# A change to a kernel

A Trainium2 kernel in raw Bass. Each change is traced through the code before it is run; then its result is given, and at the end why.

## The inputs

From the reference program:

~~~python
D_MODEL = 1024
BATCH = 1
SEQ = 1024
DEPTH = 1
DEC_BATCH = 8
DEC_SEQ = 1
PAST_LEN = 2048
PAGE_SIZE = 128
HEADS_A = 16
KV_HEADS_A = 4
GROUP_A = HEADS_A // KV_HEADS_A
HEAD_DIM_A = D_MODEL // HEADS_A
WINDOW = 128
HEADS_B = 4
DK_B = D_MODEL // 2 // HEADS_B
DV_B = D_MODEL // HEADS_B
GATE_RANK = 16
GATE_TEMP = 16.0
GLA_CHUNK = 64
PEER_HEADS = 8
N_KEYS = 128
N_EXPERTS = N_KEYS * N_KEYS
PEER_TOPK = 16
PEER_DKEY = 256
PEER_DHALF = PEER_DKEY // 2
PEER_BLOCK = 256
EPS = 1e-6
COLS = (HEADS_A * HEAD_DIM_A, KV_HEADS_A * HEAD_DIM_A, KV_HEADS_A * HEAD_DIM_A,
        HEADS_B * DK_B, HEADS_B * DK_B, HEADS_B * DV_B, HEADS_B * DV_B,
        GATE_RANK, D_MODEL, D_MODEL)
IN_COLS = sum(COLS)
kernel_name = "hybrid_swa_gla_peer_step"
_drawn_inputs = setup_inputs
def setup_inputs(seed: int = 0) -> dict:
    key = jax.random.key(seed)
    ks = jax.random.split(key, 20)
    f32 = jnp.float32
    nrm = lambda k, shape, scale: jax.random.normal(k, shape, f32) * scale
    return {
        "x_prompt": nrm(ks[0], (BATCH, SEQ, D_MODEL), 1.0),
        "x_sample": nrm(ks[1], (DEC_BATCH, DEC_SEQ, D_MODEL), 1.0),
        "cache_k_win": nrm(ks[2], (DEPTH, DEC_BATCH, WINDOW, KV_HEADS_A, HEAD_DIM_A), 1.0),
        "cache_v_win": nrm(ks[3], (DEPTH, DEC_BATCH, WINDOW, KV_HEADS_A, HEAD_DIM_A), 1.0),
        "state_gla": nrm(ks[4], (DEPTH, DEC_BATCH, HEADS_B, DK_B, DV_B), 1.0),
        "norm1_g": 1.0 + nrm(ks[5], (DEPTH, D_MODEL), 0.05),
        "w_in": nrm(ks[6], (DEPTH, D_MODEL, IN_COLS), D_MODEL ** -0.5),
        "w_gla_gate": nrm(ks[7], (DEPTH, GATE_RANK, HEADS_B * DK_B), GATE_RANK ** -0.5),
        "b_gla_gate": nrm(ks[8], (DEPTH, HEADS_B * DK_B), 0.1),
        "attn_sinks": nrm(ks[9], (DEPTH, HEADS_A), 0.5),
        "gla_norm_g": 1.0 + nrm(ks[10], (DEPTH, DV_B), 0.05),
        "w_out": nrm(ks[11], (DEPTH, D_MODEL, D_MODEL), D_MODEL ** -0.5),
        "norm2_g": 1.0 + nrm(ks[12], (DEPTH, D_MODEL), 0.05),
        "peer_wq": nrm(ks[13], (DEPTH, D_MODEL, PEER_HEADS * PEER_DKEY), D_MODEL ** -0.5),
        "peer_subkeys": nrm(ks[14], (DEPTH, PEER_HEADS, 2, N_KEYS, PEER_DHALF), PEER_DHALF ** -0.5),
        "peer_u": nrm(ks[15], (DEPTH, N_EXPERTS, D_MODEL), D_MODEL ** -0.5),
        "peer_v": nrm(ks[16], (DEPTH, N_EXPERTS, D_MODEL), 0.5),
        "final_norm_g": 1.0 + nrm(ks[17], (D_MODEL,), 0.05),
    }
def setup_inputs(seed=0):
    import zlib
    import numpy as np
    out = dict(_drawn_inputs(seed))
    spreads = {}
    factors = {}
    for name, (base, spread) in spreads.items():
        noise = np.random.default_rng([zlib.crc32(name.encode()), seed]).standard_normal(out[name].shape)
        drawn = base * np.exp(spread * noise) if base else spread * noise
        out[name] = __import__('jax').numpy.asarray(drawn.astype(out[name].dtype))
    for name, factor in factors.items():
        out[name] = (out[name] * factor).astype(out[name].dtype)
    return out
~~~

## The kernel

This version passes the check below. Parts that the changes do not touch are left out, as marked.

~~~python
# ... lines 1 to 3 stand in the diff
from contextlib import ExitStack
P = 128
D = 1024
KC = D // P
SEQ = 1024
NS = 8
TILES = SEQ // P
CHUNKS = 2
TC = TILES // CHUNKS
CT = TC * P
ST = TC
HA, KVH, HD, W = 16, 4, 64, 128
HB, DK, DV = 4, 128, 256
RANK = 16
GATE_TEMP = 16.0
EPS = 1e-6
PH, NK, TOPK = 8, 128, 16
NE = NK * NK
PAIRS = PH * TOPK
HC = 2 * PH
UC = 256
# ... lines 25 to 32 left out
SLOTS = 16
GROUPS = PAIRS // SLOTS
USES = TC * GROUPS + TC * 2 * GROUPS
ROUTE_GAPS = TC * 9 + TC + 1
# ... lines 37 to 44 stand in the diff
C_IOTA = C_MASK + 8 * 128
C_DIST_S = C_IOTA + 16
C_SLOPE_S = C_DIST_S + 128
# ... lines 48 to 66 left out
class Signal:
    def __init__(self, sem, keys):
        self.sem, self.keys, self.n = sem, {k: i + 1 for i, k in enumerate(keys)}, 0
    def at(self, key):
        return self.keys[key]
    def did(self, key):
        self.n += 1
        assert self.keys[key] == self.n, (key, self.keys[key], self.n)
        return 1
def tiles_of(c):
    return [(t, P) for t in range(TC)] + ([(ST, NS)] if c == 0 else [])
def pair_jobs(c):
    return [(0, 2, P), (2, 2, P)] + ([(ST, 1, NS)] if c == 0 else [])
def psum_jobs():
    jobs = []
    for c in range(CHUNKS):
# ... lines 83 to 103 left out
        if c == 0:
            jobs.append((("gateS",), "dve"))
        for n in range(2 * HB):
# ... lines 107 to 117 stand in the diff
                jobs += [(("vB", b, g), "dve") for g in range(2)]
        for kind, eng in (("rb", "dve"), ("gb", "act")):
            for u in range(4):
                jobs += tm(kind, u, eng)
        for t, _ in tiles_of(c):
            jobs += [(("uT", c, t, g), "act") for g in range(2)]
        for u in range(4):
# ... lines 125 to 132 stand in the diff
def sample_accumulations():
    return [("fmS",), ("ogS",), ("qS",)]
def build(nc, a, o):
# ... lines 136 to 139 left out
    with ctx:
        def sb(name, shape, dt=fp32):
            return ctx.enter_context(nc.sbuf_tensor(name, shape, dt))
        def sem(name):
            return ctx.enter_context(nc.semaphore(name))
# ... lines 145 to 147 left out
        arena = sb("arena", [P, 25 * 256])
        kaT = sb("kaT", [P, 2, P + CT])
        va = sb("va", [P, 1 + TC, KVH * HD])
        qbT = sb("qbT", [P, HB, CT])
        kbT = sb("kbT", [P, HB, CT])
        bTb = sb("bTb", [P, HB * CT])
        wring = sb("wring", [P, WR, KC, UC])
        Pbb = sb("Pbb", [P, 2 * 4 * 256])
# ... lines 156 to 161 stand in the diff
        picks = sb("picks", [P, 2, TILES, PAIRS])
        early_dots = sb("early_dots", [P, TC * PAIRS])
        gateS = sb("gateS", [NS, PAIRS])
        eidS = sb("eidS", [NS, PAIRS])
# ... lines 166 to 172 left out
        nTs = sb("nTs", [P, KC, NS])
# ... lines 174 to 197 left out
        ident = cst[:, C_ID:C_ID + P]
# ... lines 199 to 205 left out
        oa = big[:, 5 * D:10 * D].rearrange("p (t d) -> p t d", t=5)
        vog = big[:, 10 * D:15 * D].rearrange("p (t d) -> p t d", t=5)
        s0 = [big[:, 15 * D:16 * D].rearrange("p (h d) -> p h d", h=HB),
              Pbb[:, 0:D].rearrange("p (h d) -> p h d", h=HB)]
        nT = nTb[:, :].rearrange("p (k t) -> p k t", k=KC)
        qaT = arena[:, 0:8 * CT].rearrange("p (b t) -> p b t", b=8)
# ... lines 212 to 218 stand in the diff
        qh = arena[:, 5 * D:5 * D + 2 * CT].rearrange("p (n t) -> p n t", n=2)
        tmp = arena[:, 0:CT].rearrange("p (t n) -> p t n", t=TC)
        bT = bTb[:, :].rearrange("p (h t) -> p h t", h=HB)
        kTs = bTb[:, :].rearrange("p (q b s) -> p q b s", q=2, b=NS)
        keysT = bTb[:, :].rearrange("p (q n) -> p q n", q=HC)
# ... lines 224 to 226 left out
        sig = Pbb[:, D:2 * D].rearrange("p (n i c) -> p n i c", n=2, i=2)
# ... lines 228 to 235 left out
        bank = [ctx.enter_context(nc.psum_tensor(f"bank{i}", [P, 512], fp32)) for i in range(8)]
        RING = 6
        jobs = psum_jobs()
        full = Signal(sem("full"), [k for k, _ in jobs])
# ... lines 240 to 242 left out
        acc_full = Signal(sem("acc_full"), [("fmS",), ("qS",)])
        acc_free = Signal(sem("acc_free"), sample_accumulations())
        def B(key):
            return bank[number[key] % RING]
        def room(pe, key):
            n = number[key] - RING
            if n >= 0:
                before = jobs[n][0]
                pe.wait_ge(evac[owner[before]].sem, evac[owner[before]].at(before))
            return B(key)
        def emptied(eng, key):
            eng.wait_ge(evac[owner[key]].sem, evac[owner[key]].at(key))
# ... lines 255 to 257 left out
        CC = range(CHUNKS)
# ... lines 259 to 282 left out
        NG = 2 * HB
        gk = [(c, n) for c in CC for n in range(NG)]
        d_ready = Signal(sem("d_ready"), gk)
        e_ready = Signal(sem("e_ready"), gk)
        q_ready = Signal(sem("q_ready"), gk)
        k_ready = Signal(sem("k_ready"), gk)
        sc_ready = Signal(sem("sc_ready"), [(c, n, j) for c, n in gk for j in range(2)])
        s0a = Signal(sem("s0a"), range(NS))
        s0n = Signal(sem("s0n"), range(NS))
        ogb = Signal(sem("ogb"), range(NS))
        fmz = sem("fmz")
        knew = sem("knew")
        gates_k = [(k, c, u, p[0]) for c in CC for k in ("ga", "rb", "gb") for u in range(4) for p in pair_jobs(c)]
        sig_ready = Signal(sem("sig_ready"), gates_k)
# ... lines 297 to 303 stand in the diff
        n2_ready = Signal(sem("n2_ready"), both)
        n2_all = Signal(sem("n2_all"), [*CC])
        qS_ready = sem("qS_ready")
        sv_ready = Signal(sem("sv_ready"), [*CC])
        ex_ready = Signal(sem("ex_ready"), [*CC])
        picked = Signal(sem("picked"), both)
        routed = Signal(sem("routed"), [*CC])
        outs = Signal(sem("outs"), ["kSn", "kwin", "state"])
        gate_used = {k: i for i, k in enumerate(gates_k)}
# ... lines 313 to 317 left out
        ring = [big[:, r * D:(r + 1) * D] for r in range(SLOTS)]
        n2t, ht = nTb[:, 0:D], nTb[:, D:2 * D]
        acc = [nTb[:, 2 * D:3 * D], nTb[:, 3 * D:4 * D]]
        diag = [arena[:, k * P:(k + 1) * P] for k in range(SLOTS // 2)]
        gfb = arena[:, D:2 * D]
        dots, act_g, wgt = (arena[:, 2 * D + i * P:2 * D + (i + 1) * P] for i in range(3))
# ... lines 324 to 326 left out
        ix = sb("ix", [P, 2, SLOTS], u32)
        dg = sb("dg", [P, SLOTS])
        zero = arena[:, 2 * D + 3 * P:2 * D + 5 * P].bitcast(bf16)
        ixS = sb("ixS", [P, NS], u32)
        gT = sb("gT", [P, NS])
# ... lines 332 to 347 left out
        gathered = [sem(f"gathered{r}") for r in range(SLOTS)]
        slot_used = [sem(f"slot_used{r}") for r in range(SLOTS)]
        d_n2, d_h, d_gf, d_y = sem("d_n2"), sem("d_h"), sem("d_gf"), sem("d_y")
        n2_used, h_used = sem("n2_used"), sem("h_used")
        dots_ready, act_ready, wgt_ready = sem("dots_ready"), sem("act_ready"), sem("wgt_ready")
# ... lines 353 to 356 left out
        sx = {k: sem("sx_" + k) for k in ("T", "ix", "n2b", "dot", "gelu", "w", "v", "y", "rms", "out")}
# ... lines 358 to 361 left out
        def use(first, tile, phase, i, b):
            if first == 0:
                return tile * GROUPS + b + i * 2
            return tile * (2 * GROUPS) + (TC * GROUPS + phase * GROUPS + b) + i * 2
        def experts_pool(pool):
# ... lines 367 to 372 left out
            for first in (0, TC):
                if first:
                    pool.wait_ge(picked.sem, picked.at((CHUNKS - 1, TC - 1)))
                with pool.Fori(0, TC) as tile:
                    for phase in ((1,) if first == 0 else (0, 1)):
                        table = a["u"] if phase == 0 else a["v"]
                        with pool.Fori(0, GROUPS // 2) as i:
                            for b in range(2):
                                k = tile * PAIRS + i * (2 * SLOTS) + (first * PAIRS + b * SLOTS)
                                nc.gpsimd.tensor_copy(ix[:, b, :], eidx_f[:, bass.ds(k, SLOTS)]).then_inc(ix_ready, 1)
                                hold(pool, "pool", ix_ready, use(first, tile, phase, i, b) + 1)
                                for r in range(SLOTS):
                                    hold(pool, "pool", slot_used[r], use(first, tile, phase, i, b) + 1)
# ... lines 386 to 395 stand in the diff
                    .then_inc(gathered[r], 16)
            pool.wait_ge(d_out, 16 * N_OUT)
            for i in range(2):
                pool.wait_ge(d_st[i], 16 * (NS // 2))
        def experts_sp(sp):
            sp.wait_ge(evac["dve"].sem, evac["dve"].at(("s", CHUNKS - 1, HC - 1)))
# ... lines 402 to 422 left out
        def experts_dve(dve):
            v = nc.vector
            TT, STT = v.tensor_tensor, v.scalar_tensor_tensor
# ... lines 426 to 443 left out
            def sums(first, tile):
                dve.sem_inc(dots_ready, 1)
                v.memset(acc[0], 0.0)
                v.memset(acc[1], 0.0)
                dve.drain()
                dve.wait_ge(act_ready, tile + (first + 1))
# ... lines 450 to 463 stand in the diff
                dve.wait_ge(d_h, tile * 16 + (first * 16 + 16))
                TT(ysum, ysum, ht, ALU.add)
                dve.drain()
                dve.sem_inc(h_used, 1)
                dve.wait_ge(v_done, tile + (first + 1))
# ... lines 469 to 472 left out
                dve.sem_inc(y_sum, 1)
                dve.wait_ge(y_rms, tile + (first + 1))
                v.reciprocal(fs[:, 1:2], fs[:, 1:2])
                dve.drain()
                dve.wait_ge(y_free, tile + (first + 1))
                STT(yout, ysum, fs[:, 1:2], gfb, ALU.mult, ALU.mult).then_inc(y_out, 1)
# ... lines 479 to 496 stand in the diff
                    n = 2 * t + g
                    dve.wait_ge(sx["n2b"], n + 1)
                    x = ring[t][:, g * 512:(g + 1) * 512]
                    v.tensor_tensor_reduce(out=x, in0=x, in1=bank[1 + n % 4][:, :], scale=1.0, scalar=0.0, op0=ALU.mult, op1=ALU.add,
                                           accum_out=dS[:, t, g:g + 1]).then_inc(sx["dot"], 1)
# ... lines 502 to 521 left out
        def experts_act(act, route_exp):
            A = nc.scalar.activation
# ... lines 524 to 542 left out
            act.wait_ge(sx["dot"], 2 * NS + 1)
            A(aT[:, :], aT[:, :], ACT.Gelu).then_inc(sx["gelu"], 1)
            act.wait_ge(sx["y"], 1)
            A(ysq[0:NS, :], ysum[0:NS, :], ACT.Square, accum_out=fs[0:NS, 0:1])
            act.drain()
# ... lines 548 to 553 stand in the diff
                    pe.wait_ge(wgt_ready, tile + (first + 1))
                    for g in range(2):
                        mm(bank[6 + g][:, :], zero[:, 0:P], zero[:, :], start=True, stop=False)
                    with pe.Fori(0, GROUPS // 2) as i:
                        for b in range(2):
                            for k in range(SLOTS // 2):
# ... lines 560 to 562 left out
                                pe.wait_ge(gathered[r], use(first, tile, 1, i, b) * 16 + 16)
                                for g in range(2):
                                    last = mm(bank[6 + g][:, :], diag[k], ring[r][:, g * 512:(g + 1) * 512], start=False, stop=False)
                                last.then_inc(slot_used[r], 1)
# ... lines 567 to 574 stand in the diff
                    n = 2 * t + g
                    if n >= 4:
                        pe.wait_ge(sx["dot"], n - 3)
                    mm(bank[1 + n % 4][:, :], ident[0:NS, t:t + 1].broadcast_to((NS, P)), n2t[0:NS, g * 512:(g + 1) * 512],
                       start=True, stop=True).then_inc(sx["n2b"], 1)
# ... lines 580 to 589 left out
        def sample_attention_pe(pe):
            mm, tr = nc.tensor.matmul, nc.tensor.transpose
# ... lines 592 to 645 left out
        def sample_attention_dve(dve):
            v = nc.vector
            TT, TS, STT = v.tensor_tensor, v.tensor_scalar, v.scalar_tensor_tensor
# ... lines 649 to 695 left out
            dve.sem_inc(acc_free.sem, acc_free.did(("ogS",)))
        def route_tile(dve, c, t, R, gap=lambda: None):
# ... lines 698 to 795 left out
        def _(pool):
# ... lines 797 to 807 left out
            def ga_gate(c, u, p):
                p0, n, R = p
                key = ("ga", c, u, p0)
                pool.wait_ge(sig_ready.sem, sig_ready.at(key))
                x = oa[0:R, p0:p0 + n, u * UC:(u + 1) * UC]
                g.tensor_tensor(x, x, sig[0:R, gate_used[key] % 2, 0:n, :], ALU.mult).then_inc(sig_used.sem, sig_used.did(key))
            issued = [0]
            def early(to):
                while issued[0] < to:
                    e = issued[0]
                    t, k = e // PAIRS, e % PAIRS
                    if e == 0:
                        pool.wait_ge(d_scr[0], 64)
                        pool.wait_ge(d_st[0], 16 * (NS // 2))
                        pool.wait_ge(full.sem, full.at(("n2T", 0, ST, 1)))
                    if k == 0:
                        pool.wait_ge(picked.sem, picked.at((0, t)))
                    if k == ES:
                        pool.dma_start(n2e, o["n2"][t * P:(t + 1) * P, :].rearrange("p (a d) -> p a d", a=2)).then_inc(d_n2e, 16)
                    if e >= ES:
                        pool.wait_ge(early_used[e % ES], e // ES)
                    pool.indirect_dma_start(out=eslots[e % ES].rearrange("p a d -> p (a d)"), out_offset=None, in_=a["u"],
                                            in_offset=bass.IndirectOffsetOnAxis(ap=eidx[:, t, k:k + 1], axis=0))\
                        .then_inc(early_in[e % ES], 16)
                    issued[0] += 1
            def early_before(*point):
                early(min(early_at[point] + ES, TC * PAIRS))
            for c in CC:
# ... lines 836 to 844 left out
                for n in range(NG):
                    h, hf = n // 2, n % 2
                    if c:
                        early_before("gla", n, 0)
                    pool.wait_ge(e_ready.sem, e_ready.at((c, n)))
# ... lines 850 to 861 stand in the diff
                        if b == 0:
                            pool.wait_ge(sc_ready.sem, sc_ready.at((0, NG - 1, 1)))
# ... lines 864 to 879 left out
                    pool.wait_ge(outs.sem, outs.at("state"))
                    pool.dma_start(o["sp"].rearrange("h p d -> p h d"), state[:, :, :]).then_inc(d_out, 16)
                for u in range(4):
                    for p0, n, R in pair_jobs(c):
# ... lines 884 to 888 left out
                        g.tensor_tensor(x, x, sig[0:R, gate_used[key] % 2, 0:n, :], ALU.mult).then_inc(sig_used.sem, sig_used.did(key))
                        pool.wait_ge(sig_used.sem, sig_used.at(key))
                        gl = glag[0:R, :].rearrange("p (i d) -> p i d", i=1).broadcast_to((R, n, DV))
                        g.tensor_tensor(x, x, gl, ALU.mult).then_inc(gl_mul.sem, gl_mul.did(key))
                for u in range(4):
# ... lines 894 to 907 stand in the diff
                    early_before("n2", 0)
                pool.wait_ge(h_ready.sem, h_ready.at(c))
# ... lines 910 to 920 left out
        def _(pe):
            mm, tr = nc.tensor.matmul, nc.tensor.transpose
            def weights(c, kind, u):
                n = c * NU + UNITS.index((kind, u))
                pe.wait_ge(d_w[n % WR], 16 * (n // WR + 1))
                return wring[:, n % WR, :, :]
            def token_major(c, kind, u, p, lhs, lhs_s):
                p0, n, R = p
                w = wring[:, (c * NU + UNITS.index((kind, u))) % WR, :, :]
                key = (kind, c, u, p0)
                ps = room(pe, key)
                for i in range(n):
                    for k in range(KC):
                        x = lhs_s[:, k, :] if R == NS else lhs[:, k, (p0 + i) * P:(p0 + i + 1) * P]
                        last = mm(ps[0:R, i * UC:(i + 1) * UC], x, w[:, k, :], start=(k == 0), stop=(k == KC - 1))
                last.then_inc(full.sem, full.did(key))
                return last
# ... lines 938 to 948 left out
            for c in CC:
# ... lines 950 to 983 left out
                            last.then_inc(full.sem, full.did(("S", c, n, g)))
# ... lines 985 to 1024 left out
                    last.then_inc(full.sem, full.did(("gateS",)))
                emptied(pe, ("vb", c, 3, 2))
                for n in range(NG):
                    h, hf = n // 2, n % 2
                    pe.wait_ge(q_ready.sem, q_ready.at((c, n)))
                    pe.wait_ge(k_ready.sem, k_ready.at((c, n)))
                    for j in range(2):
                        col = slice(j * P, (j + 1) * P)
                        tok = slice((2 * hf + j) * P, (2 * hf + j + 1) * P)
                        for g in range(2):
# ... lines 1035 to 1038 left out
                                last = mm(ps[:, i * P:(i + 1) * P], kk, qq, start=True, stop=True)
                            last.then_inc(full.sem, full.did(("L", c, n, j, g)))
                    ps = room(pe, ("kdT", c, n))
# ... lines 1042 to 1052 stand in the diff
                        v = vog[:, t, h * DV:(h + 1) * DV]
                        ps = room(pe, ("og", c, n, j))
                        mm(ps[:, 0:DV], scTm(pe, c, n, j), v, start=True, stop=False)
                        if (n, j) != (0, 0):
                            before = (c, n, j - 1) if j else (c, n - 1, 1)
                            emptied(pe, ("st", *before))
                        mm(ps[:, 0:DV], Qd[:, 0, j * P:(j + 1) * P], state[:, h, :], start=False, stop=True)\
                            .then_inc(full.sem, full.did(("og", c, n, j)))
# ... lines 1061 to 1066 stand in the diff
                    for u in range(4):
# ... lines 1068 to 1074 stand in the diff
                    emptied(pe, ("uT", c, t, 1))
                for u in range(4):
                    unit(c, "wo", u)
                for t, R in tiles_of(c):
                    pe.wait_ge(n2_ready.sem, n2_ready.at((c, t)))
                    for g in range(2):
                        turn(("n2T", c, t, g), oa, t, R, g)
# ... lines 1082 to 1107 stand in the diff
                        ps = room(pe, ("sR", g))
                        for i in range(4):
                            last = mm(ps[0:NS, i * P:(i + 1) * P], qSs[:, 4 * g + i, :], keysT[:, 4 * g + i, :], start=True, stop=True)
                        last.then_inc(full.sem, full.did(("sR", g)))
            experts_pe(pe)
        @block.scalar
        def _(act):
            A = nc.scalar.activation
# ... lines 1116 to 1127 left out
            def sigmoid(kind, c, u, p):
                p0, n, R = p
                key = (kind, c, u, p0)
                ps = filled(act, key)
                s = gate_used[key]
                if s >= 2:
                    before = gates_k[s - 2]
                    act.wait_ge(sig_used.sem, sig_used.at(before))
                x = A(sig[0:R, s % 2, 0:n, :], ps[0:R, 0:n * UC].rearrange("p (i c) -> p i c", i=n), ACT.Sigmoid)
                x.then_inc(sig_ready.sem, sig_ready.did(key))
                if kind != "rb":
                    act.wait_ge(sig_ready.sem, sig_ready.at(key))
                    act.sem_inc(evac["act"].sem, evac["act"].did(key))
# ... lines 1141 to 1148 left out
            for c in CC:
# ... lines 1150 to 1225 left out
                A(Tt, Tt, ACT.Ln, bias=1.0).then_inc(t_ready.sem, t_ready.did(c))
                if c == 0:
# ... lines 1228 to 1256 stand in the diff
                        act.wait_ge(d_s0[b % 2], 16 * (b // 2 + 1))
                        for h in range(HB):
                            last = A(s0[b % 2][:, h, :], s0[b % 2][:, h, :], ACT.Copy, scale=aS[:, h, b:b + 1])
                        act.drain()
                        act.sem_inc(s0a.sem, s0a.did(b))
                    act.wait_ge(acc_free.sem, acc_free.at(("ogS",)))
# ... lines 1263 to 1288 left out
        def _(dve):
            v = nc.vector
            TT, TS, STT = v.tensor_tensor, v.tensor_scalar, v.scalar_tensor_tensor
            def done(x, key):
                return x.then_inc(evac["dve"].sem, evac["dve"].did(key))
# ... lines 1294 to 1296 left out
            def early(*point):
                k = len(points)
                points.append(point)
                assert EARLY[k][0] == point or EARLY[k][0] == point + (k,)
                products(EARLY[k][1])
# ... lines 1302 to 1314 left out
            for c in CC:
# ... lines 1316 to 1347 left out
                for n in range(NQ + 2):
                    if n < NQ:
                        t, q, s = n // 4, n % 4, n % 4
                        for g in range(2):
                            key = ("S", c, n, g)
                            ps = filled(dve, key)
                            if g == 0 and n >= 2:
                                dve.wait_ge(full.sem, full.at(("PT", c, n - 2, 1)))
                            for i in range(2):
# ... lines 1357 to 1373 stand in the diff
                        key = ("O", c, m)
# ... lines 1375 to 1387 stand in the diff
                    ps = filled(dve, ("kwin",))
                    done(v.tensor_copy(kwin, ps[:, 0:KVH * HD]), ("kwin",))
                    dve.wait_ge(evac["dve"].sem, evac["dve"].at(("kwin",)))
                    dve.sem_inc(outs.sem, outs.did("kwin"))
# ... lines 1392 to 1412 left out
                def differences(n):
                    h, hf = n // 2, n % 2
# ... lines 1415 to 1427 stand in the diff
                    h, hf = n // 2, n % 2
                    if n == 0:
                        differences(0)
# ... lines 1431 to 1438 stand in the diff
                        for g in range(2):
                            key = ("L", c, n, j, g)
                            ps = filled(dve, key)
# ... lines 1442 to 1464 stand in the diff
                    dve.sem_inc(outs.sem, outs.did("state"))
                dve.wait_ge(ssO.sem, ssO.at(c))
                v.reciprocal(rsO[:, :, :], rsO[:, :, :])
                dve.drain()
                for u in range(4):
                    for p0, n, R in pair_jobs(c):
# ... lines 1471 to 1476 left out
                        done(last, key)
                        dve.drain()
# ... lines 1479 to 1487 stand in the diff
                        ps = filled(dve, key)
                        x = xh[0:R, p0:p0 + n, u * UC:(u + 1) * UC]
# ... lines 1490 to 1530 left out
                    dve.wait_ge(acc_full.sem, acc_full.at(("qS",)))
# ... lines 1532 to 1541 left out
    at = HA * HD
# ... lines 1543 to 1556 left out
    w_in, w_out, wq = x["w_in"][0], x["w_out"][0], x["peer_wq"][0]
# ... lines 1558 to 1586 left out
~~~

## The check

Each version is built for the chip and then run in the instruction-level simulator with its race detector on. The run must end, and the outputs must be finite and agree with the reference within bounds. A version can fail by a data race, a semaphore race, a deadlock, NaN or inf, wrong values, a read of memory that it has not written, or a refusal by the build. The simulator fills memory that was never written with NaN and refuses most reads of bytes that still belong to an earlier tile.

## Change 1, to the kernel above

~~~diff
--- before.py
+++ after.py
@@ -1,3 +1,4 @@
+import itertools
 import numpy as np
 import concourse.bass as bass
 from concourse import mybir
@@ -37,8 +38,9 @@
 N_OUT = 3 + 1 + 2 + 1
 EARLY = ([(("route", i), 2) for i in range(ROUTE_GAPS)]
          + [x for n in range(4 * TC + 2)
-            for x in ([(("scores", n), 4)] if n < 4 * TC else []) + ([(("values", n - 2), 4)] if n >= 2 else [])]
-         + [(("gla", n, i), (3, 4, 4, 3)[i]) for n in range(2 * HB) for i in range(4)]
+            for x in ([(("scores", n, i), 1) for i in range(4)] if n < 4 * TC else [])
+            + ([(("values", n - 2, i), 2) for i in range(2)] if n >= 2 else [])]
+         + [(("gla", n, i), (2, 1, 2, 1, 2, 1, 2, 3)[i]) for n in range(2 * HB) for i in range(8)]
          + [(("rb", i), 4) for i in range(8)] + [(("gb", i), 6) for i in range(8)]
          + [(("wo", i), 2) for i in range(6)] + [(("n2", 0), 4)] + [(("best", q), 3) for q in range(HC)])
 C_ID, C_DIST, C_RESET, C_MASK = 0, 128, 384, 512
@@ -107,11 +109,11 @@
             for j in range(2):
                 jobs += [(("L", c, n, j, g), "dve") for g in range(2)]
             jobs += [(("kdT", c, n), "act")]
+            for j in range(2):
+                jobs += [(("og", c, n, j), "act"), (("st", c, n, j), "dve")]
             for p in pair_jobs(c):
                 if (p[0] != 0) == n % 2:
                     jobs.append((("ga", c, n // 2, p[0]), "act"))
-            for j in range(2):
-                jobs += [(("og", c, n, j), "act"), (("st", c, n, j), "dve")]
         if c == 0:
             jobs.append((("kSt",), "dve"))
             for b in range(NS):
@@ -125,8 +127,9 @@
             jobs += tm("wo", u, "dve")
         for t, _ in tiles_of(c):
             jobs += [(("n2T", c, t, g), "act") for g in range(2)]
-        for q in range(HC):
-            jobs += [(("q", c, q), "act"), (("s", c, q), "dve")]
+        for q in range(HC + 1):
+            jobs += [(("q", c, q), "act")] if q < HC else []
+            jobs += [(("s", c, q - 1), "dve")] if q >= 1 else []
         if c == 0:
             jobs += [(("sR", g), "dve") for g in range(4)]
     return jobs
@@ -156,6 +159,7 @@
         glag = sb("glag", [P, DV])
         state = sb("state", [P, HB, DV])
         scT = sb("scT", [P, 2, P])
+        E0b = sb("E0b", [P, 256])
         kdTok = sb("kdTok", [P, 2, P])
         val = sb("val", [P, 1 + TC, HC, TOPK])
         idx = sb("idx", [P, 1 + TC, HC, TOPK], u32)
@@ -212,7 +216,8 @@
         PT = arena[:, 4096:6144].rearrange("p (n g c) -> p n g c", n=2, g=2)
         Y = arena[:, 0:HB * CT].rearrange("p (h t) -> p h t", h=HB)
         Tt = arena[:, HB * CT:2 * HB * CT].rearrange("p (h t) -> p h t", h=HB)
-        E = arena[:, 0:9 * 256].rearrange("p (l t) -> p l t", l=9)
+        E = arena[:, 0:8 * 256].rearrange("p (l t) -> p l t", l=8)
+        E0 = [arena[:, 8 * 256:9 * 256], E0b[:, :]]
         Qd = arena[:, 9 * 256:17 * 256].rearrange("p (l t) -> p l t", l=8)
         Kd = arena[:, 17 * 256:25 * 256].rearrange("p (l t) -> p l t", l=8)
         junkO = arena[:, 0:5 * D].rearrange("p (t h d) -> p t h d", t=5, h=HB)
@@ -297,7 +302,7 @@
         sig_used = Signal(sem("sig_used"), gates_k)
         rb_mul = Signal(sem("rb_mul"), [k for k in gates_k if k[0] == "rb"])
         gl_mul = Signal(sem("gl_mul"), [k for k in gates_k if k[0] == "rb"])
-        gb_mul = Signal(sem("gb_mul"), [k for k in gates_k if k[0] == "gb"])
+        u_ready = Signal(sem("u_ready"), [*CC])
         ssO = Signal(sem("ssO"), [*CC])
         rstdO = Signal(sem("rstdO"), [*CC])
         h_ready = Signal(sem("h_ready"), [*CC])
@@ -386,10 +391,9 @@
                                     pool.indirect_dma_start(out=ring[r], out_offset=None, in_=table,
                                                             in_offset=bass.IndirectOffsetOnAxis(ap=ix[:, b, r:r + 1], axis=0))\
                                         .then_inc(gathered[r], 16)
+            pool.wait_ge(sx["ix"], 1)
             for r in range(SLOTS):
                 pool.wait_ge(slot_used[r], USES + 1)
-            pool.wait_ge(sx["ix"], 1)
-            for r in range(SLOTS):
                 table = a["u"] if r < NS else a["v"]
                 pool.indirect_dma_start(out=ring[r], out_offset=None, in_=table,
                                         in_offset=bass.IndirectOffsetOnAxis(ap=ixS[:, r % NS:r % NS + 1], axis=0))\
@@ -450,14 +454,22 @@
                 k = (tile + first) * PAIRS
                 TT(wgt, act_g, gate_f[:, k:k + PAIRS] if first == 0 else gate_f[:, bass.ds(k, PAIRS)], ALU.mult).then_inc(wgt_ready, 1)
                 dve.drain()
-                with dve.Fori(0, GROUPS // 2) as i:
-                    for b in range(2):
-                        for r in range(1, SLOTS, 2):
-                            s = acc[(r // 2) % 2]
-                            dve.wait_ge(slot_used[(r - 4) % SLOTS], use(first, tile, 1, i, b) + (2 if r >= 4 else 1))
-                            dve.wait_ge(gathered[r], use(first, tile, 1, i, b) * 16 + 16)
-                            STT(s, ring[r], wgt[:, bass.ds(i * (2 * SLOTS) + (b * SLOTS + r), 1)], s, ALU.mult, ALU.add)\
-                                .then_inc(slot_used[r], 1)
+                def odd_slots(before, w):
+                    for r in range(1, SLOTS, 2):
+                        s = acc[(r // 2) % 2]
+                        dve.wait_ge(slot_used[(r - 4) % SLOTS], before + (2 if r >= 4 else 1))
+                        dve.wait_ge(gathered[r], before * 16 + 16)
+                        STT(s, ring[r], w(r), s, ALU.mult, ALU.add).then_inc(slot_used[r], 1)
+                if first == 0:
+                    groups = iter(range(GROUPS))
+                    def group():
+                        for j in itertools.islice(groups, 1):
+                            odd_slots(tile * GROUPS + j, lambda r: wgt[:, j * SLOTS + r:j * SLOTS + r + 1])
+                    route_tile(dve, CHUNKS - 1, tile, P, group)
+                else:
+                    with dve.Fori(0, GROUPS // 2) as i:
+                        for b in range(2):
+                            odd_slots(use(first, tile, 1, i, b), lambda r: wgt[:, bass.ds(i * (2 * SLOTS) + (b * SLOTS + r), 1)])
                 dve.drain()
                 TT(ysum, acc[0], acc[1], ALU.add)
                 dve.drain()
@@ -479,18 +491,17 @@
                 dve.drain()
             for t in range(TC):
                 v.tensor_copy(dots, early_dots[:, t * PAIRS:(t + 1) * PAIRS])
-                route_tile(dve, CHUNKS - 1, t, P)
                 sums(0, t)
             gates(dve, CHUNKS - 1)
+            dve.wait_ge(sx["T"], 1)
+            v.tensor_copy(ixS[:, :], bank[0][:, 0:NS])
+            v.tensor_copy(gT[:, :], bank[0][:, NS:2 * NS])
+            dve.drain()
+            dve.sem_inc(sx["ix"], 1)
             with dve.Fori(0, TC) as tile:
                 hold(dve, "dve", d_n2, tile * 16 + 16)
                 products(tile)
                 sums(TC, tile)
-            dve.wait_ge(sx["T"], 1)
-            v.tensor_copy(ixS[:, :], bank[0][:, 0:NS])
-            v.tensor_copy(gT[:, :], bank[0][:, NS:2 * NS])
-            dve.drain()
-            dve.sem_inc(sx["ix"], 1)
             for t in range(NS):
                 dve.wait_ge(gathered[t], USES * 16 + 16)
                 for g in range(2):
@@ -548,6 +559,9 @@
             A(fs[0:NS, 1:2], fs[0:NS, 0:1], ACT.Sqrt, scale=1.0 / D, bias=epst[0:NS, 0:1]).then_inc(sx["rms"], 1)
         def experts_pe(pe):
             mm, tr = nc.tensor.matmul, nc.tensor.transpose
+            emptied(pe, ("s", CHUNKS - 1, HC - 1))
+            tr(bank[0][:, 0:NS], eidS[:, :], ident[0:NS, 0:NS])
+            tr(bank[0][:, NS:2 * NS], gateS[:, :], ident[0:NS, 0:NS]).then_inc(sx["T"], 1)
             for first in (0, TC):
                 with pe.Fori(0, TC) as tile:
                     pe.wait_ge(v_free, tile + (first + 1))
@@ -567,8 +581,6 @@
                     for g in range(2):
                         last = mm(bank[6 + g][:, :], zero[:, 0:P], zero[:, :], start=False, stop=True)
                     last.then_inc(v_done, 1)
-            tr(bank[0][:, 0:NS], eidS[:, :], ident[0:NS, 0:NS])
-            tr(bank[0][:, NS:2 * NS], gateS[:, :], ident[0:NS, 0:NS]).then_inc(sx["T"], 1)
             pe.wait_ge(d_n2, TC * 16 + 16)
             for t in range(NS):
                 for g in range(2):
@@ -850,12 +862,16 @@
                     if n >= 1:
                         pool.wait_ge(full.sem, full.at(("kdT", c, n - 1)))
                     kb = kbT[:, h:h + 1, hf * 256:(hf + 1) * 256].broadcast_to((P, 8, 256))
-                    g.tensor_tensor(Kd, E[:, 1:9, :], kb, ALU.mult).then_inc(k_ready.sem, k_ready.did((c, n)))
+                    g.tensor_tensor(Kd, E, kb, ALU.mult).then_inc(k_ready.sem, k_ready.did((c, n)))
                     if c:
-                        early_before("gla", n, 2)
-                    for p in pair_jobs(c):
-                        if (p[0] != 0) == n % 2:
-                            ga_gate(c, n // 2, p)
+                        early_before("gla", n, 3)
+                    if n:
+                        for p in pair_jobs(c):
+                            if (p[0] != 0) == (n - 1) % 2:
+                                ga_gate(c, (n - 1) // 2, p)
+                for p in pair_jobs(c):
+                    if (p[0] != 0) == (NG - 1) % 2:
+                        ga_gate(c, (NG - 1) // 2, p)
                 pool.dma_start(keysT, a["keysT"]).then_inc(d_keys[c], 16)
                 if c == 0:
                     for b in range(NS):
@@ -894,14 +910,11 @@
                     for p0, n, R in pair_jobs(c):
                         key = ("gb", c, u, p0)
                         x = vog[0:R, p0:p0 + n, u * UC:(u + 1) * UC]
-                        y = oa[0:R, p0:p0 + n, u * UC:(u + 1) * UC]
                         if c:
                             early_before("gb", 2 * u + p0 // 2)
                         pool.wait_ge(sig_ready.sem, sig_ready.at(key))
                         pool.wait_ge(gl_mul.sem, gl_mul.at(("rb", c, u, p0)))
-                        g.tensor_tensor(x, x, sig[0:R, gate_used[key] % 2, 0:n, :], ALU.mult).then_inc(gb_mul.sem, gb_mul.did(key))
-                        pool.wait_ge(gb_mul.sem, gb_mul.at(key))
-                        g.tensor_tensor(y, y, x, ALU.add).then_inc(sig_used.sem, sig_used.did(key))
+                        g.tensor_tensor(x, x, sig[0:R, gate_used[key] % 2, 0:n, :], ALU.mult).then_inc(sig_used.sem, sig_used.did(key))
                 pool.wait_ge(sig_used.sem, sig_used.at(key))
                 pool.dma_start(g2b, a["g2"].partition_broadcast(P)).then_inc(d_g2[c], 16)
                 if c:
@@ -1042,11 +1055,6 @@
                     for j in range(2):
                         last = tr(ps[:, j * P:(j + 1) * P], Kd[:, 7, j * P:(j + 1) * P], ident)
                     last.then_inc(full.sem, full.did(("kdT", c, n)))
-                    if n % 2 == 0:
-                        weights(c, "ga", n // 2)
-                    for p in pair_jobs(c):
-                        if (p[0] != 0) == n % 2:
-                            token_major(c, "ga", n // 2, p, nT, nTs)
                     emptied(pe, ("kdT", c, n))
                     for j in range(2):
                         t = 2 * hf + j
@@ -1061,6 +1069,11 @@
                         ps = room(pe, ("st", c, n, j))
                         mm(ps[:, 0:DV], kdTok[:, j, :], v, start=True, stop=True)\
                             .then_inc(full.sem, full.did(("st", c, n, j)))
+                    if n % 2 == 0:
+                        weights(c, "ga", n // 2)
+                    for p in pair_jobs(c):
+                        if (p[0] != 0) == n % 2:
+                            token_major(c, "ga", n // 2, p, nT, nTs)
                 if c == 0:
                     sample_gla_pe(pe)
                 for kind in ("rb", "gb"):
@@ -1068,7 +1081,7 @@
                         unit(c, kind, u)
                 for i, (t, R) in enumerate(tiles_of(c)):
                     if i == 0:
-                        pe.wait_ge(sig_used.sem, sig_used.at(("gb", c, 3, pair_jobs(c)[-1][0])))
+                        pe.wait_ge(u_ready.sem, u_ready.at(c))
                     for g in range(2):
                         turn(("uT", c, t, g), oa, t, R, g)
                 for t, R in tiles_of(c):
@@ -1082,26 +1095,29 @@
                 for t, R in tiles_of(c):
                     emptied(pe, ("n2T", c, t, 1))
                 pe.wait_ge(d_keys[c], 16)
-                for q in range(HC):
-                    if q % 2 == 0:
-                        w = weights(c, "wq", q // 2)
-                    lhs = [w[:, k, (q % 2) * P:(q % 2 + 1) * P] for k in range(KC)]
-                    ps = room(pe, ("q", c, q))
-                    if c == 0:
-                        if q == 0:
-                            pe.wait_ge(acc_free.sem, acc_free.at(("ogS",)))
+                for q in range(HC + 1):
+                    if q < HC:
+                        if q % 2 == 0:
+                            w = weights(c, "wq", q // 2)
+                        lhs = [w[:, k, (q % 2) * P:(q % 2 + 1) * P] for k in range(KC)]
+                        ps = room(pe, ("q", c, q))
+                        if c == 0:
+                            if q == 0:
+                                pe.wait_ge(acc_free.sem, acc_free.at(("ogS",)))
+                            for k in range(KC):
+                                last = mm(bank[6][:, q * NS:(q + 1) * NS], lhs[k], nTs[:, k, :], start=(k == 0), stop=(k == KC - 1))
+                            if q == HC - 1:
+                                last.then_inc(acc_full.sem, acc_full.did(("qS",)))
                         for k in range(KC):
-                            last = mm(bank[6][:, q * NS:(q + 1) * NS], lhs[k], nTs[:, k, :], start=(k == 0), stop=(k == KC - 1))
-                        if q == HC - 1:
-                            last.then_inc(acc_full.sem, acc_full.did(("qS",)))
-                    for k in range(KC):
-                        last = mm(ps[:, :], lhs[k], nT[:, k, :], start=(k == 0), stop=(k == KC - 1))
-                    last.then_inc(full.sem, full.did(("q", c, q)))
-                    emptied(pe, ("q", c, q))
-                    ps = room(pe, ("s", c, q))
-                    for t in range(TC):
-                        last = mm(ps[:, t * P:(t + 1) * P], qh[:, q % 2, t * P:(t + 1) * P], keysT[:, q, :], start=True, stop=True)
-                    last.then_inc(full.sem, full.did(("s", c, q)))
+                            last = mm(ps[:, :], lhs[k], nT[:, k, :], start=(k == 0), stop=(k == KC - 1))
+                        last.then_inc(full.sem, full.did(("q", c, q)))
+                    if q >= 1:
+                        m = q - 1
+                        emptied(pe, ("q", c, m))
+                        ps = room(pe, ("s", c, m))
+                        for t in range(TC):
+                            last = mm(ps[:, t * P:(t + 1) * P], qh[:, m % 2, t * P:(t + 1) * P], keysT[:, m, :], start=True, stop=True)
+                        last.then_inc(full.sem, full.did(("s", c, m)))
                 if c == 0:
                     pe.wait_ge(qS_ready, 1)
                     for g in range(4):
@@ -1228,29 +1244,33 @@
                     A(tS[:, :, :], tS[:, :, :], ACT.Ln, bias=1.0).then_inc(aS_out, 1)
                     act.wait_ge(aS_in, 2)
                     A(aS[:, :, :], yS[:, :, :], ACT.Exp, scale=1.0 / GATE_TEMP)
+                def decays(n):
+                    h, hf = n // 2, n % 2
+                    act.wait_ge(d_ready.sem, d_ready.at((c, n)))
+                    if n == 0:
+                        act.drain()
+                    A(E0[n % 2], bT[:, h, hf * 256:(hf + 1) * 256], ACT.Exp, scale=1.0 / GATE_TEMP)
+                    A(E, E, ACT.Exp, scale=1.0 / GATE_TEMP)
+                    act.drain()
+                    act.sem_inc(e_ready.sem, e_ready.did((c, n)))
+                decays(0)
                 for n in range(NG):
                     h, hf = n // 2, n % 2
-                    act.wait_ge(d_ready.sem, d_ready.at((c, n)))
-                    if n:
-                        emptied(act, ("st", c, n - 1, 1))
-                        act.wait_ge(q_ready.sem, q_ready.at((c, n - 1)))
-                    A(E[:, 0, :], bT[:, h, hf * 256:(hf + 1) * 256], ACT.Exp, scale=1.0 / GATE_TEMP)
-                    A(E[:, 1:9, :], E[:, 1:9, :], ACT.Exp, scale=1.0 / GATE_TEMP)
-                    act.drain()
-                    act.sem_inc(e_ready.sem, e_ready.did((c, n)))
                     key = ("kdT", c, n)
                     ps = filled(act, key)
                     if n:
                         act.wait_ge(full.sem, full.at(("st", c, n - 1, 1)))
                     copy(kdTok[:, :, :], key, ps[:, 0:2 * P].rearrange("p (j c) -> p j c", j=2))
-                    for p in pair_jobs(c):
-                        if (p[0] != 0) == n % 2:
-                            sigmoid("ga", c, n // 2, p)
                     for j in range(2):
                         key = ("og", c, n, j)
                         ps = filled(act, key)
                         act.wait_ge(full.sem, full.at(("st", c, n, j)))
                         copy(vog[:, 2 * hf + j, h * DV:(h + 1) * DV], key, ps[:, 0:DV])
+                    if n + 1 < NG:
+                        decays(n + 1)
+                    for p in pair_jobs(c):
+                        if (p[0] != 0) == n % 2:
+                            sigmoid("ga", c, n // 2, p)
                 if c == 0:
                     act.drain()
                     for b in range(NS):
@@ -1357,17 +1377,21 @@
                                 last = STT(Pb[:, n % 2, 2 * g + i, :], dist, SL[4 * q + 2 * g + i], ps[:, i * 256:(i + 1) * 256],
                                            ALU.mult, ALU.add)
                             done(last, key)
+                            if c:
+                                early("scores", n, g)
                         dve.drain()
                         if c == 0 and t == 0:
                             v.memset(Pb[:, n % 2, :, 0:P], NEG)
                             dve.drain()
                         v.tensor_reduce(mx[:, s, :], Pb[:, n % 2, :, :], axis=AX.X, op=ALU.max)
                         dve.drain()
+                        if c:
+                            early("scores", n, 2)
                         STT(nm[:, s, :], mx[:, s, :], -1.0, nsink[:, 4 * q:4 * q + 4], ALU.mult, ALU.min)
                         dve.drain()
                         TT(sk[:, s, :], nm[:, s, :], nsink[:, 4 * q:4 * q + 4], ALU.subtract).then_inc(nm_ready.sem, nm_ready.did((c, n)))
                         if c:
-                            early("scores", n)
+                            early("scores", n, 3)
                     if n >= 2:
                         m = n - 2
                         t, q, s = m // 4, m % 4, m % 4
@@ -1375,13 +1399,15 @@
                         ps = filled(dve, key)
                         TT(rden[:, s, :], rsum[:, s, :], esink[:, s, :], ALU.add)
                         dve.drain()
+                        if c:
+                            early("values", m, 0)
                         v.reciprocal(rden[:, s, :], rden[:, s, :])
                         dve.drain()
                         done(TT(oa[:, t, q * 256:(q + 1) * 256].rearrange("p (i d) -> p i d", i=4),
                                 ps[:, 0:256].rearrange("p (i d) -> p i d", i=4),
                                 rden[:, s, :].rearrange("p (i o) -> p i o", o=1).broadcast_to((P, 4, HD)), ALU.mult), key)
                         if c:
-                            early("values", m)
+                            early("values", m, 1)
                 if c == 0:
                     sample_attention_dve(dve)
                 if c == CHUNKS - 1:
@@ -1415,13 +1441,13 @@
                     b = bT[:, h, hf * 256:(hf + 1) * 256]
                     for l in range(LV):
                         m = (P // 2) >> l
-                        e = E[:, 1 + l, :].rearrange("p (n two m) -> p n two m", two=2, m=m)
+                        e = E[:, l, :].rearrange("p (n two m) -> p n two m", two=2, m=m)
                         bb = b.rearrange("p (n two m) -> p n two m", two=2, m=m)
                         edge = bb[:, :, 0, m - 1:m].broadcast_to((P, P // m, m))
                         TT(e[:, :, 1, :], bb[:, :, 1, :], edge, ALU.subtract)
                         TT(e[:, :, 0, :], edge, bb[:, :, 0, :], ALU.subtract)
                     b2 = b.rearrange("p (j t) -> p j t", j=2)
-                    TT(E[:, 8, :].rearrange("p (j t) -> p j t", j=2), b2[:, :, P - 1:P].broadcast_to((P, 2, P)), b2, ALU.subtract)
+                    TT(E[:, 7, :].rearrange("p (j t) -> p j t", j=2), b2[:, :, P - 1:P].broadcast_to((P, 2, P)), b2, ALU.subtract)
                     dve.drain()
                     dve.sem_inc(d_ready.sem, d_ready.did((c, n)))
                 for n in range(NG):
@@ -1431,8 +1457,11 @@
                     dve.wait_ge(e_ready.sem, e_ready.at((c, n)))
                     if n:
                         dve.wait_ge(full.sem, full.at(("og", c, n - 1, 1)))
-                    qb = qbT[:, h:h + 1, hf * 256:(hf + 1) * 256].broadcast_to((P, 8, 256))
-                    TT(Qd, E[:, 0:8, :], qb, ALU.mult).then_inc(q_ready.sem, q_ready.did((c, n)))
+                    qb = qbT[:, h:h + 1, hf * 256:(hf + 1) * 256]
+                    TT(Qd[:, 1:8, :], E[:, 0:7, :], qb.broadcast_to((P, 7, 256)), ALU.mult)
+                    TT(Qd[:, 0:1, :], E0[n % 2].rearrange("p (o t) -> p o t", o=1), qb, ALU.mult)
+                    dve.drain()
+                    dve.sem_inc(q_ready.sem, q_ready.did((c, n)))
                     if c:
                         early("gla", n, 0)
                     for j in range(2):
@@ -1442,23 +1471,27 @@
                             done(TT(M1[:, 4 * g:4 * g + 4, :], ps[:, :].rearrange("p (l t) -> p l t", l=4), masks[:, 4 * g:4 * g + 4, :],
                                     ALU.mult), key)
                         dve.drain()
+                        if c:
+                            early("gla", n, 1 + 2 * j)
                         if n:
                             dve.wait_ge(full.sem, full.at(("og", c, n - 1, j)))
                         v.tensor_reduce(scT[:, j, :], M1.rearrange("p l t -> p t l"), axis=AX.X, op=ALU.add)\
                             .then_inc(sc_ready.sem, sc_ready.did((c, n, j)))
                         dve.drain()
                         if c:
-                            early("gla", n, 1 + j)
+                            early("gla", n, 2 + 2 * j)
                     for j in range(2):
                         key = ("st", c, n, j)
                         ps = filled(dve, key)
-                        done(STT(state[:, h, :], state[:, h, :], E[:, 0, j * P + P - 1:j * P + P], ps[:, 0:DV], ALU.mult, ALU.add), key)
+                        done(STT(state[:, h, :], state[:, h, :], E0[n % 2][:, j * P + P - 1:j * P + P], ps[:, 0:DV], ALU.mult, ALU.add), key)
                         dve.drain()
+                        if c:
+                            early("gla", n, 5 + j)
                     if n + 1 < NG:
                         dve.wait_ge(k_ready.sem, k_ready.at((c, n)))
                         differences(n + 1)
                     if c:
-                        early("gla", n, 3)
+                        early("gla", n, 7)
                 if c == 0:
                     sample_gla_dve(dve)
                 else:
@@ -1479,9 +1512,17 @@
                         dve.sem_inc(rb_mul.sem, rb_mul.did(key))
                         if c:
                             early("rb", 2 * u + p0 // 2)
-                if c:
-                    for i in range(8):
-                        early("gb", i)
+                for u in range(4):
+                    for p0, n, R in pair_jobs(c):
+                        key = ("gb", c, u, p0)
+                        if c:
+                            early("gb", 2 * u + p0 // 2)
+                        dve.wait_ge(sig_used.sem, sig_used.at(key))
+                        x = vog[0:R, p0:p0 + n, u * UC:(u + 1) * UC]
+                        y = oa[0:R, p0:p0 + n, u * UC:(u + 1) * UC]
+                        TT(y, y, x, ALU.add)
+                dve.drain()
+                dve.sem_inc(u_ready.sem, u_ready.did(c))
                 for u in range(4):
                     for p0, n, R in pair_jobs(c):
                         key = ("wo", c, u, p0)
~~~

### Trace

1. Hunks in order.
   - `itertools` is imported. `EARLY` splits the scores, values and gla points.
   - `psum_jobs` moves `ga` after `og`/`st` and delays each `s` by one `q`.
   - `E0b` is added (1024 bytes per partition). `E` becomes 8 planes, with `E0` as two buffers.
   - `gb_mul` becomes `u_ready`, so the semaphore count is unchanged.
   - The Pool tail takes its `sx["ix"]` wait first. `sums` passes the odd-slot work as the gap of `route_tile`.
   - The sample transposes into `bank[0]` and their copies move earlier.
   - Pool defers `ga_gate` by one trip, and DVE takes over the `gb` add. PE order follows the jobs.
   - ACT gets `decays`, one trip ahead. DVE gets new `early` calls and the new `E` indices.

2. Planes. Does every level still meet its partner? Differences write `E[:, l]` for l=0..6 and `E[:, 7]` for the last. `Kd` multiplies all 8, which are the old 1..8. `Qd[:, 1:8]` takes `E[:, 0:7]` and `Qd[:, 0:1]` takes `E0[n % 2]`. The old code had E0 and levels 0..6. Shapes are (P,7,256) and (P,1,256). `E0[0]` is arena 2048..2303, between `E` and `Qd` at 2304. `E0b` is written by `decays(1)` before DVE reads it under `e_ready`. The mapping agrees.

3. ACT lost `emptied(act, ("st", c, n - 1, 1))` and the `q_ready` wait. Can `decays(n+1)` overwrite live data? It waits for `d_ready` at n+1. DVE raises that in `differences(n+1)`, after the drained `Qd` product of n, after both `st` updates of n, and after `k_ready` of n from Pool. So `E` has no reader left. `E0[(n+1)%2]` was last read in trip n-1, earlier still on DVE. At n=6, `decays(7)` writes `E0b`, last read at n=5. At n=0, `E0[0]` overlaps `Tt`, which ACT wrote; `d_ready` of 0 follows the DVE work that yields `bT`, and the added `act.drain()` covers ACT's own write. The removed waits are covered.

4. `junkO` (arena 0..5119) and `keysT` (over `bT`) come later. ACT in trip 7 has waited for `kdT`, `og` and `st` full, so PE and Pool reads are done. The last `E0[0]` read (n=6) precedes `d_ready` of 7. Pool waits `e_ready` of 7 before the keys DMA, and that follows the last ACT read of `bT`.

5. Job order and slots. Per n the jobs are L×4, kdT, og0, st0, og1, st1, ga. PE issues the same, ACT evacuates kdT, og0, og1, ga, and DVE L×4, st0, st1, so the `did` asserts hold. With two ga jobs (chunk 0, n odd), kdT of n+1 needs the first ga emptied. For n=1 those are gate indices 1 and 2. Index 2 waits for `sig_used` of index 0, done by Pool in trip 1 after `Kd`. `decays(2)` needs only `k_ready` of 1, which Pool gives before that gate. For n=3, index 5 waits for index 3, which is the n=2 gate in Pool trip 3. For n=7, index 11 waits for 9, which is the n=6 gate in Pool trip 7. No cycle appears.

6. q/s pipeline. PE issues q0, q1, s0, q2, s1, …, q15, s14, s15, and the jobs list the same. `qh` slot m%2: q2 goes into slot 0 only after q2 is full, and s0 was issued before it; the Trainium skill's TensorE page states that matmuls complete in program order. The slot is safe.

7. Early points. Scores 1×4=4, values 2×2=4, gla 2+1+2+1+2+1+2+3=14: totals are unchanged. DVE calls scores 0,1,2,3; values 0,1; gla 0, then 1,2, then 3,4, then 5,6, then 7. That is the list order. Can Pool hang at `early_before("gla", n, 3)`? It needs DVE products of points 0..2, hence L of j=0, hence `k_ready` of n, already raised. Apart from the waits at `e == 0` and `k == 0`, each gather waits only for its own slot, so issue proceeds with DVE. After (7,3), DVE needs three products before st0 while Pool sits at the last `ga_gate`; Pool has issued ES beyond that point. The value of ES is left out. Whether left-out Pool lines name a scores point is not visible either.

8. The `gb` add. Pool multiplies `vog` by sig and raises `sig_used`; DVE waits for that key and adds into `oa`. Rows and columns match, chunk 0's sample pair included. Later keys touch other columns. DVE drains and raises `u_ready` once per chunk, and PE waits for it before `uT`. In chunk 1, DVE does `early("gb", k)` before waiting for key k, while Pool's `early_before("gb", k)` needs only products before k. No cycle.

9. `g2b` is loaded after `sig_used` of the last key. Formerly that implied the `vog` read was over; now DVE may still read `vog`. Does `g2b` lie in `vog`? Its definition is left out. `sig` itself is a D-wide region, which would explain the wait equally well. This stays unproved.

10. `sums` in the first pass. `before = tile * GROUPS + j` equals `use(0, tile, 1, i, b)` with j=2i+b. Tile 0, j=0: `gathered[r]` ≥ 16. Tile 3, j=7: before=31, 512. `slot_used` targets are before+1 or +2, as in the loop form. The lambda is called while j is current. Eight groups need at least eight gap calls; `ROUTE_GAPS = TC*9 + TC + 1` indicates nine per tile, and `islice` yields nothing on a ninth. `wgt` is drained before the call, and a drain precedes the final `acc` sum. `route_tile` now runs while `acc`, `wgt` and `diag` are live; its scratch is left out. It already coexisted with `dots`, and with `ring` gathers.

11. Can the first pass hang on `picked`? Pool waits for `picked` of (1,3) only after issuing all first-pass gathers, and `route_tile` needs only those gathers. `gates` still follows all four tiles.

12. Sample transposes. `emptied(pe, ("s", 1, 15))` covers all DVE evacuations, and PE has waited for every `q` evacuation, so `bank[0]` is free. Chunk 0's DVE work filled `eidS` and `gateS` earlier. The experts stage then uses banks 1..4 and 6, 7, so `bank[0]` survives until the copies. DVE waits for `sx["T"]`, copies, drains, raises `sx["ix"]`; Pool waits for that before the sample gathers. `ixS` and `gT` belong to no ring slot. The Pool tail keeps the `slot_used` wait at `USES + 1` per slot before each gather.

13. Weighing. The printed orders, counts and indices close. What remains rests on left-out places: `g2b`, the scratch of `route_tile`, ES, and space for 1 KiB. The riskiest new access is ACT's look-ahead write of `E` and `E0`, closed by `act.wait_ge(d_ready.sem, d_ready.at((c, n)))`. The forecast is a pass; a data race at one of the unseen aliases would be the likeliest failure.

Verdict before the run: it passes the check (chance of passing: 77 in 100).

### Result

The version failed with a data race.

~~~text
RaceCondition: Single-core race (core 0)
READ(arena) without proper synchronization with prior op WRITE(arena) which is DVE instruction #2981, but this READ is only synchronized with DVE instructions through #2980.
Prior Instruction I-14456 : DVE TensorCopy wait:S[d_gf]>=16 out=[dt.float32@arena_set+2048:[[6400, 128], [1, 128]]] in=[dt.float32@early_dots_set:[[512, 128], [1, 128]]] 
Current Instruction I-9947 : ACT Activation wait:S[dots_ready]>=R[Activation_tmp_9944] out=[dt.float32@arena_set+2176:[[6400, 128], [1, 128]]] in=[dt.float32@arena_set+2048:[[6400, 128], [1, 128]], 0, 1, 0] func=ActivationFunctionType.Gelu  update:S[act_ready]++1
~~~

## Trying a fix

The prior WRITE is the DVE `tensor_copy` of `early_dots` into `dots`, at arena element 2 * D = 2048. The current READ is the ACT Gelu, which reads 2048 and writes `act_g` at 2176; it waits only on `dots_ready` and so covers DVE through #2980, not copy #2981. `sums` opens with `dve.sem_inc(dots_ready, 1)`, a separate increment that does not wait for the copy to complete. Before the change, `route_tile(dve, CHUNKS - 1, t, P)` stood between the two, and likely its drains finished the copy. The change deleted that line and runs routing later, inside `sums`. A drain between copy and increment is needed. It belongs in the first-pass loop, the only printed place where the copy meets `sums` directly; the printed `ixS`, `gT`, `Qd` and `gb` increments already follow drains.

~~~diff
--- before.py
+++ after.py
@@ -492,4 +492,5 @@
             for t in range(TC):
                 v.tensor_copy(dots, early_dots[:, t * PAIRS:(t + 1) * PAIRS])
+                dve.drain()
                 sums(0, t)
             gates(dve, CHUNKS - 1)
~~~

With the drain, each of the four first-pass copies completes before `dots_ready` rises, so Gelu reads finished data. The drain waits on no other engine and changes no semaphore count or space total, so it brings no new deadlock. The remaining risk is a fault that this one hid: `route_tile` now runs while `acc` and `wgt` are live, and its scratch and number of gap calls are left out. That keeps the chance below certainty. Chance of passing: 88 in 100.

The patched version passed the check.

The pass confirms that the missing drain was the failing order, and no second fault showed in the simulator; the patched version was not run on a chip. The patch cures the fault and keeps every part of change 1. An increment attached to the copy, in place of the first-pass `sem_inc`, would be another place. That `route_tile` drained is a guess at left-out lines, and marked so.

## Why change 1 failed

The rule comes from the Trainium skill's PSUM page: a semaphore increment on a sequencer instruction is no completion signal for an earlier engine instruction, while a drain waits until the engine is idle.

Before change 1, `route_tile` stood between copy and increment, and its left-out drains likely protected them. On a chip ACT could read stale `dots` and pass wrong values to `wgt`. That follows from the skill's rule; not run on a chip.

The trace in hindsight. Step 10 went wrong. It followed `odd_slots`, `wgt` and `acc` through the new `sums`, noted that `route_tile` now runs inside it, and did not look at what the call had separated. It named `dots` only as something `route_tile` "already coexisted with". No step asked who completes `v.tensor_copy(dots, ...)` before the signal. Neighbouring lines in the same kernel show the needed form, such as `TT(ysum, ysum, ht, ALU.add)`, `dve.drain()`, `dve.sem_inc(h_used, 1)`.

Step 13's claim that the printed orders close is false for the same reason, and it pointed to unseen aliases as the likeliest race. Step 12 stated that earlier DVE work had filled `eidS` and `gateS` without a printed line for it. The recounts in steps 5 and 7 (gate indices, totals 4, 4 and 14, three products before `st` of `j` = 0) hold. The patched version leaves the places left open in steps 9 and 10 unchanged, and it passed.

To carry over. When a call is moved out from between an engine write and a standalone `sem_inc`, check that a drain or a wait that covers the write still completes that write before the signal, or that the write itself carries the signal, because the moved call may have held the only drain.
